# A change to a kernel

A Trainium2 kernel in raw Bass. Each change is traced through the code before it is run; then its result is given, and at the end why.

## The inputs

From the reference program:

~~~python
D_MODEL = 1024
BATCH = 1
SEQ = 256
DEPTH = 2
CHUNK = 64
N_META = 16
ROPE_THETA = 10000.0
EPS = 1e-6
A_HEADS = 4
A_DK = 128
A_DV = 128
A_CONV = 4
B_HEADS = 4
B_DH = 128
IDX_HEADS = 8
IDX_DIM = 64
TOPK_MAX = 256
TOPK_DIV = 4
Q_BLOCK = 64
D_FF = 2816
FFN_CONV = 3
A_WIDTH = A_HEADS * A_DV
B_WIDTH = B_HEADS * B_DH
IN_SPLITS = (A_HEADS * A_DK, A_HEADS * A_DK, A_WIDTH, A_WIDTH, A_HEADS, A_HEADS,
             B_WIDTH, B_DH, B_DH, IDX_HEADS * IDX_DIM, IDX_DIM, IDX_HEADS)
IN_COLS = sum(IN_SPLITS)
SPLIT_POINTS = tuple(int(c) for c in np.cumsum(IN_SPLITS)[:-1])
BLOCK = 128
A_HEADS_2 = 8
A_HEAD_DIM = 64
A_WIDTH_2 = A_HEADS_2 * A_HEAD_DIM
DILATED = ((128, 1), (512, 4), (2048, 16))
B_WIDTH_2 = D_MODEL - A_WIDTH_2
SCONV_WIDTH = 3
IN_SPLITS_2 = (A_WIDTH_2, A_WIDTH_2, A_WIDTH_2, B_WIDTH_2, B_WIDTH_2, B_WIDTH_2)
IN_WIDTH = sum(IN_SPLITS_2)
RET_HEADS = 4
RET_KDIM = D_MODEL // RET_HEADS
RET_VDIM = 2 * D_MODEL // RET_HEADS
RET_CHUNK = 128
def setup_inputs(seed=0):
    out = dict(first_inputs(seed))
    for name, value in second_inputs(seed + 1).items():
        if name != "x":
            out[name + "_2"] = value
    return out
def setup_inputs(seed=0):
    import zlib
    import numpy as np
    out = dict(_drawn_inputs(seed))
    spreads = {}
    factors = {'a_out_norm': 3.113,
     'q_norm': 5.896,
     'k_norm': 7.864,
     'even_q_gain_2': 8.0,
     'even_k_gain_2': 8.0,
     'odd_norm_2': 3.732,
     'ret_gn_gain_2': 7.271,
     'ffn_norm_2': 3.486}
    for name, (base, spread) in spreads.items():
        noise = np.random.default_rng([zlib.crc32(name.encode()), seed]).standard_normal(out[name].shape)
        drawn = base * np.exp(spread * noise) if base else spread * noise
        out[name] = __import__('jax').numpy.asarray(drawn.astype(out[name].dtype))
    for name, factor in factors.items():
        out[name] = (out[name] * factor).astype(out[name].dtype)
    return out
~~~

## The kernel

This version passes the check below. Parts that the changes do not touch are left out, as marked.

~~~python
import math
from contextlib import ExitStack
import numpy as np
import concourse.bass as bass
from concourse import mybir
F32 = mybir.dt.float32
F32R = mybir.dt.float32r
ACT = mybir.ActivationFunctionType
ALU = mybir.AluOpType
AX = mybir.AxisListType.X
ds = bass.ds
P = 128
# ... lines 13 to 65 left out
    put("cols", col)
    put("half", (p[:, None] // 64 == p[None, :] // 64))
    def angles(dim, n_tok):
        inv = (1.0 / (f(10000.0) ** (np.arange(0, dim, 2, dtype=f) / f(dim)))).astype(f)
        return (np.arange(n_tok, dtype=f)[:, None] * inv[None, :]).astype(f)
    for name, dim in (("a", P), ("i", IDX_DIM)):
        ang = angles(dim, T)
        rows = p % (dim // 2)
        put("cos_" + name, np.cos(ang).T[rows])
        sign = np.where(p % dim < dim // 2, -1.0, 1.0)
        put("sin_" + name, sign[:, None] * np.sin(ang).T[rows])
    for l in UPPER:
        s, c = p[:, None], p[None, :]
        put(f"level{l}", (s >> (l + 1) == c >> (l + 1)) & ((c >> l) % 2 == 1) & ((s >> l) % 2 == 0))
    put("upto", p[:, None] <= p[None, :])
    q = np.arange(SEQ).reshape(2, P).T
    limit = (q // CHUNK + 1) * CHUNK
    barred = np.where(np.arange(SEQ)[None, None, :] < limit[:, :, None], 0.0, INVALID)
    put("barred0", barred[:, 0, 0:P])
    put("barred1", barred[:, 1, :])
    first, first_at = np.concatenate(parts, 1), dict(at)
    parts.clear()
    at.clear()
    t, s = np.arange(SEQ)[:, None], np.arange(SEQ)[None, :]
    back = t - s
    count = sum(((back >= 0) & (back % d == 0) & (back // d <= w // d)).astype(f) for w, d in ((128, 1), (512, 4), (2048, 16)))
    put("count", count.reshape(2, P, SEQ).transpose(1, 0, 2))
    put("unseen", np.where(count > 0, 0.0, -BIG).reshape(2, P, SEQ).transpose(1, 0, 2))
    half = P
    inv = (f(10000.0) ** (-np.arange(half, dtype=f) / f(half))).astype(f)
    ang = (np.arange(SEQ, dtype=f)[:, None] * inv[None, :]).astype(f)
    put("cos_r", np.cos(ang).T)
    put("sin_r", np.sin(ang).T)
    for h in range(4):
        log_g = np.log1p(-(2.0 ** (-5.0 - h)))
        dec = np.where(back >= 0, np.exp(log_g * np.maximum(back, 0)), 0.0) * 256 ** -0.5
        dec = dec.T.reshape(2, P, SEQ)
        put(f"decay{h}", np.concatenate([dec[0], dec[1][:, P:]], 1))
    second = np.concatenate(parts, 1)
    return {"arrays": {"c1": first, "c2": second}, "places": (first_at, at, first.shape[1], second.shape[1])}
def plan_aux(jobs):
    place, used, q = {}, [0] * 4, 0
    for job in jobs:
        n, names = job[1:] if isinstance(job, tuple) else (1, [job])
        step = len(names) // 4
        for name in names:
            used[q % 4] += 1
            place[name] = (q % 4, used[q % 4], step)
            q += 1
        for b in range(4):
            used[b] += (n - 1) * step
    return place, used
class Own:
    def __init__(self, eng, sem):
        self.eng, self.sem, self.base, self.n = eng, sem, 0, 0
    def done(self, ins):
        ins.then_inc(self.sem, 1)
        self.n += 1
        return self.n
    def wait(self, n=None):
        self.eng.wait_ge(self.sem, self.base + (self.n if n is None else n))
JOBS = (
    ["ms1", "ssq", "ssk", "ta", "sik", "gc", "gb0", "gb1", "tv"]
    + ["kk0", "qk0", "kk1", "qk1"] + ["gb2", "kk2", "qk2"]
# ... lines 130 to 136 stand in the diff
PLACE, AUX_PER = plan_aux(JOBS)
IX_HEADS = (
    tuple(tuple(range(e, IDX_HEADS, 2)) for e in range(2)),
    tuple((4 * (e // 2) + e % 2, 4 * (e // 2) + e % 2 + 2) for e in range(4)),
)
JOBS2 = (
    ["ems"] + [f"eq{c}" for c in range(4)] + ["e00", "e01"] + [f"e1{e}" for e in range(4)] + [f"et0{g}" for g in range(2)]
    + [f"et1{g}{b}" for g in range(2) for b in range(2)] + ["ev0", "ev1", "emf", "oms"]
    + [f"os{h}" for h in range(4)] + [f"oo{h}{e}" for h in range(4) for e in range(2)]
    + [f"ow{h}" for h in range(4)] + ["omf"]
)
PLACE.update(plan_aux(JOBS2)[0])
PER = {
    "panel_in": 16 * M_LAYER, "whi": 4 * M_LAYER, "wlo": 4 * M_LAYER, "whi_used": 2 * M_LAYER, "panel_done": 2 * M_LAYER,
    "lin_read": R_LAYER, "ab_in": 16, "iab": 1,
    "sq": DC, "rstd": 2, "n": 2 * DC, "nh": DC, "nl": DC,
    "conv": 12, "silu": 3, "sq_heads": 2, "sq_att": 1, "sq_ik": 1, "rn": 2, "roots": 2, "stored_q": 16, "roots_q": 16, "stored_k": 16, "roots_k": 16, "qk_unit": 2, "att_unit": 3,
    "sp_in": 1, "sp_ln": 1, "gt": 2, "eg": 4, "dec": 3, "kdx": 1, "qe": 1,
    "rates_out": 3 * 16, "rates_in": 3 * 16, "rates_exp": 1, "rope_cos": 4, "rope_sin": 4, "swapped": 2 * 4 * 16, "keys_crossed": 2 * 16, "queries_crossed": 2 * 16, "rope": 4, "score": 6, "ml": 2 * len(UPPER), "mt_out": 3 * 16, "mt_in": 3 * 16, "solved": 1, "bt_out": 2 * 16, "b_out": 3 * 16, "x_back": 2 * 16, "a_back": 3 * 16,
    "nmx": 3, "soft": 2, "pn": 3, "ob_h": 3, "sqo": 3, "rno": 4, "oa": 4, "oa_h": 4, "oa_l": 4,
    "gates": 12, "y": 8, "yh": 4, "yl": 4,
    "tap": 2 * 11, "gate_silu": 2 * 11, "ah": 2 * 11, "al": 2 * 11,
    "act_own": 0, "dve_own": 0,
}
PER["act_own"] = 4
PER["dve_own"] = 158
SECOND = ("xh", "xl", "sqs", "xg", "xgs", "ufirst", "c2_in", "sq2", "rstd2", "n2", "nh2", "nl2", "raw2", "esq", "ern", "eunit", "enmx", "esoft", "epn", "eob_h", "egh", "econv",
          "eb_h", "eb_l", "oraw", "orot", "osc", "osq", "osum", "ovar", "ogate", "og_h", "og_l", "tap2", "silu2", "conv2", "ah2", "al2")
def bf(ap, axis, shape):
    return ap.unsqueeze(axis).to_broadcast(shape)
def build(nc, a, places, out):
    ctx = ExitStack()
    consts_at1, consts_at2, n1, n2 = places
    with ctx:
        sem = {name: ctx.enter_context(nc.semaphore(name)) for name in PER if name not in ("panel_in", "lin_read")}
        for name in ("ident_in", "gain_in", "x_in0", "x_in1", "x_in2", "x_in3", "ones_in", "tables_in", "rates_loaded", "zeroed", "blank", "scratch", "gains_in", "gains2_in", "par_in", "stored", "cleared", "pe_stood", "dve_stood", *SECOND):
            sem[name] = ctx.enter_context(nc.semaphore(name))
        panel_in = [ctx.enter_context(nc.semaphore(f"panel_in{i}")) for i in range(4)]
        lin_read = [ctx.enter_context(nc.semaphore(f"lin_read{i}")) for i in range(4)]
        aux_full = [ctx.enter_context(nc.semaphore(f"aux_full{i}")) for i in range(4)]
        aux_read = [ctx.enter_context(nc.semaphore(f"aux_read{i}")) for i in range(4)]
        lin = [ctx.enter_context(nc.psum_tensor(f"lin{i}", [P, 512], F32)) for i in range(4)]
        aux = [ctx.enter_context(nc.psum_tensor(f"aux{i}", [P, 512], F32)) for i in range(4)]
        base = nc.sbuf_usable_end - nc.sbuf_bytes_remaining
        base = (base + 63) // 64 * 64
        def tile(name, shape, at, dt=F32):
            size = 4 * int(np.prod(shape[1:]))
            assert at % 32 == 0 and at + size <= nc.sbuf_usable_end, (name, at + size - nc.sbuf_usable_end)
            return nc.alloc_sbuf_tensor_at(name, shape, dt, offset=at), (at + size + 31) // 32 * 32
        hT, o = tile("hT", [P, DC, T], base)
        nH, o = tile("nH", [P, DC, T], o, F32R)
        nL, o = tile("nL", [P, DC, T], o, F32R)
        stage, o = tile("stage", [P, 2, DC, PANEL], o)
        wH, o = tile("wH", [P, 2, DC, PANEL], o, F32R)
        wL, o = tile("wL", [P, 2, DC, PANEL], o, F32R)
        c1, o = tile("c1", [P, n1], o)
        par, o = tile("par", [P, 2 * DEPTH, 2 * P], o)
        rates, o = tile("rates", [P, DEPTH, 8], o)
        parL, o = tile("parL", [P, 2 * P + 8], o)
        o = (o + 63) // 64 * 64
        arena = o
        def const(name, n, parts=P):
            return c1[0:parts, consts_at1[name]:consts_at1[name] + n]
        ident, ones = const("ident", P), const("ones", P)
# ... lines 201 to 428 left out
        def multiply(pe, m, s, rnd, groups, width, start=True, stop=True, banks=lin, late=None, behind_first=False, rows_=P, between=None):
# ... lines 430 to 441 left out
            if between:
                between()
# ... lines 444 to 532 left out
        def _(sp):
# ... lines 534 to 550 left out
            def layer(l):
# ... lines 552 to 584 left out
                def gate(i, s):
                    load(sp, m0 + M_GATE + i, s, whole(w_gate, l, DC, i * 512 + s * PANEL))
# ... lines 587 to 602 left out
                gate(0, 0)
# ... lines 604 to 606 left out
                gate(0, 1)
# ... lines 608 to 622 left out
                gate(1, 0)
                gate(1, 1)
# ... lines 625 to 627 left out
                with sp.Fori(2, 4) as i:
                    for s in range(2):
                        gate(i, s)
# ... lines 631 to 738 left out
        def _(pe):
# ... lines 740 to 760 left out
            def layer(l):
# ... lines 762 to 815 left out
                def gate(i, slots=(0, 1), between=None):
                    for s in slots:
                        multiply(pe, m0 + M_GATE + i, s, r0 + R_GATE + i, halves(s, nH[:, :, ts], nL[:, :, ts]), w_ts, between=between)
# ... lines 819 to 859 left out
                                    t.then_inc(filled(f"ix{j}{e}"), 1)
                def below(level):
                    for b in (1, 2):
                        if level > UPPER[0]:
                            pe.wait_ge(*read(f"X{b}_{level - 1}", l))
                        else:
                            pe.wait_ge(sem["x_back"], at("x_back", l, 32))
                        pe.wait_ge(sem["ml"], at("ml", l, 2 * (level - UPPER[0]) + b))
                    name, last = f"Y_{level}", level == UPPER[-1]
                    ps = begin(name, l)
                    for h in range(4):
                        for b in (1, 2):
                            if last:
                                to, rows_ = ps[HALF:P, (4 * (b - 1) + h) * HALF:(4 * (b - 1) + h + 1) * HALF], slice(0, HALF)
                            else:
                                to, rows_ = ps[half_rows(b), h * HALF:(h + 1) * HALF], slice(0, P)
                            t = mm(to, ML[b][rows_, h, 0:HALF], first_halves(X[b], level)[rows_, h])
                    t.then_inc(filled(name), 1)
                    if last:
                        for b in (1, 2):
                            ps = begin(f"T{b}_{level}", l)
                            for h in range(4):
                                t = nc.tensor.transpose(ps[:, h * P:(h + 1) * P], X[b][:, h, :], ident)
                            t.then_inc(filled(f"T{b}_{level}"), 1)
                    elif level > UPPER[0]:
                        ps = begin(f"T_{level}", l)
                        for h in range(4):
                            for b in (1, 2):
                                for g in range(2):
                                    p0 = (b - 1) * HALF + 32 * g
                                    t = mm(ps[p0:p0 + 32, h * P:(h + 1) * P], X[b][:, h, 64 * g + 32:64 * g + 64], ident)
                        t.then_inc(filled(f"T_{level}"), 1)
                def joined(level):
                    pe.wait_ge(*read(f"Y_{level}", l))
                    if level < UPPER[-1]:
                        pe.wait_ge(*(read(f"T_{level}", l) if level > UPPER[0] else (sem["a_back"], at("a_back", l, 48))))
                        ps = [begin(f"X{b}_{level}", l) for b in (1, 2)]
                        for h in range(4):
                            for b in (1, 2):
                                t = mm(ps[b - 1][:, h * HALF:(h + 1) * HALF], late_rows[half_rows(b), h, :], Y[half_rows(b), 0, h, :])
                                if h == 3:
                                    t.then_inc(filled(f"X{b}_{level}"), 1)
                        return
                    for b in (1, 2):
                        pe.wait_ge(*read(f"T{b}_{level}", l))
                        ps = begin(f"A{b}", l)
                        for h in range(4):
                            t = mm(ps[0:HALF, h * HALF:(h + 1) * HALF], Y[HALF:P, b - 1, h, :], A[b][HALF:P, h, HALF:P])
                        t.then_inc(filled(f"A{b}"), 1)
                gate(0, [0])
                index_products(0)
                index_products(1)
                gate(0, [1])
                pe.wait_ge(sem["sq_att"], at("sq_att", l, 1))
                for h, name in enumerate([f"sbq{h}" for h in range(4)] + ["sbk"]):
                    mm(begin(name, l)[:, 0:T], ones, sq_att[:, h, :]).then_inc(filled(name), 1)
                below(4)
                for b in range(3):
                    n = TB[b][1]
                    for name, off in ((f"kt{b}", 4), (f"vt{b}", 8)):
                        ps = begin(name, l)
                        if off == 8 and b == 0:
                            pe.wait_ge(sem["silu"], at("silu", l, 3))
                        for h in range(4):
# ... lines 924 to 933 stand in the diff
                        ps = begin("s0", l)
                        for h in range(4):
                            t = mm(ps[0:META, h * META:(h + 1) * META], rawT[:, 16 + h, 0:META], bkr[:, 0:META])
                        t.then_inc(filled("s0"), 1)
                        return
                    for h in range(4):
                        name = f"s{'abcd'[h]}{j}"
                        mm(begin(name, l)[:, 0:KEYS[j]], rawT[:, 16 + h, tok(j)], bkr[:, 0:KEYS[j]]).then_inc(filled(name), 1)
                def state_seen(b):
                    pe.wait_ge(*read(f"dS{b - 1}", l))
                    ps = begin(f"kS{b}", l)
                    for h in range(4):
                        t = mm(ps[:, h * P:(h + 1) * P], cT[:, 4 + h, tok(b)], S[:, h, :])
                    t.then_inc(filled(f"kS{b}"), 1)
                def new_values(b):
                    n = TB[b][1]
                    rhs = R if b else vt[0:n, 0]
                    if b:
                        pe.wait_ge(*read(f"kS{b}", l))
                    pe.wait_ge(*(read(f"A{b}", l) if b else (sem["a_back"], at("a_back", l, 48))))
                    ps = begin(f"vn{b}", l)
                    if b == 0:
                        stand(pe, "pe_stood")
                    for h in range(4):
                        t = mm(ps[0:n, h * P:(h + 1) * P], A[b][:, h, :], rhs[:, h, :])
                    t.then_inc(filled(f"vn{b}"), 1)
                def delta_out(b):
                    n = TB[b][1]
                    pe.wait_ge(*read(f"vn{b}", l))
                    if b:
                        pe.wait_ge(sem["qe"], at("qe", l, 1))
                    ps = begin(f"o{b}", l)
                    for h in range(4):
                        if b:
                            mm(ps[:, h * n:(h + 1) * n], S[:, h, :], cT[:, h, tok(b)], True, False)
                        t = mm(ps[:, h * n:(h + 1) * n], vn[0:n, h, :], QD[b][:, h, :], b == 0, True)
                    t.then_inc(filled(f"o{b}"), 1)
                    if b < 2:
                        ps = begin(f"dS{b}", l)
                        for h in range(4):
                            t = mm(ps[:, h * P:(h + 1) * P], kd[0:n, b, h, :], vn[0:n, h, :])
                        t.then_inc(filled(f"dS{b}"), 1)
                def weights_turned(j):
                    pe.wait_ge(sem["pn"], at("pn", l, 1 + j))
                    if j == 0:
                        ps = begin("pt0", l)
                        stand(pe, "pe_stood")
                        for h in range(4):
                            t = nc.tensor.transpose(ps[0:META, h * META:(h + 1) * META], P0[:, h, :], ident[0:META, 0:META])
                        t.then_inc(filled("pt0"), 1)
                        return
                    for b in range(j + 1):
                        name = f"pt{b}_{j}"
                        ps = begin(name, l)
                        for h in range(4):
                            t = nc.tensor.transpose(ps[0:TB[b][1], h * P:(h + 1) * P], Pm[:, h, tok(b)], ident)
                        t.then_inc(filled(name), 1)
                def weighted_values(j, parts=None):
                    parts = parts or tuple(range(j + 1))
                    ps = bank(f"pv{j}") if parts[0] else begin(f"pv{j}", l)
                    if j == 0:
                        pe.wait_ge(*read("pt0", l))
                        mm(ps[:, 0:4 * META], vtok[0:META, 0, :], PT[0:META, 0, 0:4 * META]).then_inc(filled("pv0"), 1)
                        return
                    for b in parts:
                        n = TB[b][1]
                        pe.wait_ge(*read(f"pt{b}_{j}", l))
# ... lines 1001 to 1016 stand in the diff
                scores(2)
                delta_out(1)
                weighted_values(1)
                state_seen(2)
                weights_turned(2)
                new_values(2)
                weighted_values(2, (0,))
                delta_out(2)
                weighted_values(2, (1, 2))
                pe.wait_ge(sem["sqo"], at("sqo", l, 3))
                def squares_of(heads):
                    for h in heads:
                        mm(begin(f"so{h}", l)[:, 0:T], ones, sqo[:, h, :]).then_inc(filled(f"so{h}"), 1)
                squares_of((0, 1))
                gate(3, [1], between=lambda: squares_of((2, 3)))
                pe.wait_ge(*read("pv2", l))
                stand(pe, "pe_stood")
                with pe.Fori(0, 2) as i:
                    for s in range(2):
                        if s:
                            for b in range(4):
                                begin(f"br{b}", l, i)
                        multiply(pe, m0 + M_BRANCH + i, s, r0 + R_BRANCH + i,
                                 [(2 - 2 * br + c, slice(c * P, c * P + P), [(4 * br + k, oH[:, 4 * br + k, ts], oL[:, 4 * br + k, ts]) for k in range(4)])
                                  for br in (1, 0) for c in range(2)], w_ts, banks=[bank(f"br{b}") for b in range(4)] if s else lin,
                                 late=(2, (sem["oa_l"], at("oa_l", l, 4))))
                    for b in range(4):
                        pe.sem_inc(filled(f"br{b}"), 1)
                multiply_first(pe, m0 + M_OUT, r0 + R_OUT, halves(0, nH[:, :, ts], nL[:, :, ts]), w_ts,
                               lambda pair: (sem["yh"], at("yh", l, pair + 1)), lambda pair: (sem["yl"], at("yl", l, pair + 1)), at_once=True)
                multiply(pe, m0 + M_OUT, 1, r0 + R_OUT, halves(1, nH[:, :, ts], nL[:, :, ts]), w_ts, behind_first=True)
                for s in range(2):
                    multiply(pe, m0 + M_OUT + 1, s, r0 + R_OUT + 1, halves(s, nH[:, :, ts], nL[:, :, ts]), w_ts)
                multiply_raw(pe, m0 + M_UP, r0 + R_UP, halves(0, xH[:, :, ts], xL[:, :, ts]), w_ts, 2 * l + 1, lambda: mean_square("ms2", l, 2, ts))
                multiply(pe, m0 + M_UP, 1, r0 + R_UP, halves(1, xH[:, :, us], xL[:, :, us]), w_us, behind_first=True)
                multiply_second(pe, m0 + M_UP + 1, r0 + R_UP + 1, halves(0, nH[:, :, ts], nL[:, :, ts]), w_ts,
                                lambda pair: (sem["nh"], at("nh", l, pair + 5)), lambda pair: (sem["nl"], at("nl", l, pair + 5)))
                multiply(pe, m0 + M_UP + 1, 1, r0 + R_UP + 1, halves(1, nH[:, :, us], nL[:, :, us]), w_us)
                with pe.Fori(2, 11) as i:
                    for s, (cols, w) in enumerate(((ts, w_ts), (us, w_us))):
                        multiply(pe, m0 + M_UP + i, s, r0 + R_UP + i, halves(s, nH[:, :, cols], nL[:, :, cols]), w)
                with pe.Fori(0, 2) as i:
                    for p in range(6):
                        k0, n = DOWN_K[p % 3]
                        pe.wait_ge(sem["al"], at("al", l, k0 + n))
                        multiply(pe, m0 + M_DOWN + 3 * i + p // 2, p % 2, r0 + R_DOWN + i,
                                 [(2 * (p // 3) + c, slice(c * P, c * P + P), [(k, aH[:, k0 + k, 0:w_us], aL[:, k0 + k, 0:w_us]) for k in range(n)])
                                  for c in range(2)], w_us, start=p % 3 == 0, stop=p % 3 == 2)
            for l in range(DEPTH):
                layer(l)
            L = DEPTH
            def multiply_tok(m, s, rnd):
                pe.wait_ge(sem["whi"], 4 * m + 2 * s + 2)
                for j in range(2):
                    pe.wait_ge(lin_read[2 * s + j], rnd)
                    to, rows_ = lin[2 * s + j][:, 0:PANEL], slice(j * P, j * P + P)
                    for k in range(DC):
                        mm(to, nH[:, k, rows_], wH[:, s, k, :], k == 0, False)
                        t = mm(to, nL[:, k, rows_], wH[:, s, k, :], False, False)
                t.then_inc(sem["whi_used"], 1)
                pe.wait_ge(sem["wlo"], 4 * m + 2 * s + 6)
                for j in range(2):
                    for k in range(DC):
                        t = mm(lin[2 * s + j][:, 0:PANEL], nH[:, k, j * P:j * P + P], wL[:, s, k, :], False, k == DC - 1)
# ... lines 1081 to 1231 left out
        def _(act):
# ... lines 1233 to 1271 left out
            def layer(l):
# ... lines 1273 to 1386 left out
                def gate(i):
                    x = rawT[:, 4 * i:4 * i + 4, ts]
                    for b in range(4):
                        act.wait_ge(lin_read[b], r0 + R_GATE + i + 1)
                    f(x, x, Exp, scale=-1.0).then_inc(sem["gates"], 1)
                    act.wait_ge(sem["gates"], at("gates", l, 3 * i + 1))
                    f(x, x, Ln, bias=one_col).then_inc(sem["gates"], 1)
                    act.wait_ge(sem["gates"], at("gates", l, 3 * i + 2))
                    f(x, x, Exp, scale=-1.0).then_inc(sem["gates"], 1)
# ... lines 1396 to 1405 left out
                def below(level):
                    if level < UPPER[-1]:
                        inverse_read(f"Y_{level}", Y[:, 0])
                        if level > UPPER[0]:
                            inverse_read(f"T_{level}", late_rows)
                        return
                    name = f"Y_{level}"
                    act.wait_ge(*full(name, l))
                    f(Y[HALF:P], bank(name)[HALF:P, :].rearrange("p (b h c) -> p b h c", b=2, h=4), Copy).then_inc(emptied(name), 1)
                    for b in (1, 2):
                        inverse_read(f"T{b}_{level}", A[b])
# ... lines 1417 to 1427 left out
                below(4)
# ... lines 1429 to 1433 left out
                below(5)
                gate(0)
                gate_hi(1, [1])
                below(6)
                def new_values(b):
                    n = TB[b][1]
                    act.wait_ge(*full(f"vn{b}", l))
                    f(vn[0:n], bank(f"vn{b}")[0:n, :].rearrange("p (h d) -> p h d", h=4), Copy).then_inc(emptied(f"vn{b}"), 1)
                def delta_out(b):
                    act.wait_ge(sem["qe"], at("qe", l, 1))
                    act.wait_ge(*full(f"o{b}", l))
                    ps = bank(f"o{b}")[:, 0:4 * TB[b][1]].rearrange("p (h c) -> p h c", h=4)
                    f(sqo[:, :, tok(b)], ps, Square).then_inc(sem["sqo"], 1)
                    f(oA[:, :, tok(b)], ps, Copy).then_inc(emptied(f"o{b}"), 1)
# ... lines 1448 to 1454 left out
                def weights_turned(j):
                    for b in range(j + 1):
                        n, w = TB[b][1], 4 * TB[j][1]
                        name = f"pt{b}_{j}" if j else "pt0"
                        act.wait_ge(*full(name, l))
                        f(PT[0:n, b, 0:w], bank(name)[0:n, 0:w], Copy).then_inc(emptied(name), 1)
# ... lines 1461 to 1463 left out
                new_values(0)
                softmax(0)
                gate_hi(2, [0])
                delta_out(0)
                gate(1)
                gate_hi(2, [1])
                weights_turned(0)
                softmax(1)
                new_values(1)
                weighted_values(0)
                weights_turned(1)
                gate(2)
                softmax(2)
                delta_out(1)
                weighted_values(1)
                gate_hi(3, [0])
                weights_turned(2)
                new_values(2)
                delta_out(2)
# ... lines 1483 to 1494 left out
                gate(3)
# ... lines 1496 to 1726 left out
        def _(dve):
# ... lines 1728 to 1759 left out
            def layer(l):
# ... lines 1761 to 1930 left out
                def joined(level):
                    for b in (1, 2):
                        name, x = f"X{b}_{level}", first_halves(X[b], level)
                        dve.wait_ge(*full(name, l))
                        v.tensor_tensor(x, x, bank(name)[:, 0:4 * HALF].rearrange("p (h g n) -> p h g n", h=4, n=1 << level), ALU.subtract).then_inc(emptied(name), 1)
# ... lines 1936 to 1985 left out
                joined(4)
# ... lines 1987 to 1995 left out
                masked(6)
                split_lo(dve, m0 + M_GATE + 2, 0)
                joined(5)
                added(3, queries, tmp4[:, :, :])
                take_eight(1)
                gate_lo(1, [1])
                take_eight(2)
                split_lo(dve, m0 + M_GATE + 2, 1)
                def greatest(j):
                    n = P if j else META
                    if j:
                        own.wait()
                        for h in range(4):
                            name = f"s{'abcd'[h]}{j}"
                            dve.wait_ge(*full(name, l))
                            v.tensor_tensor(Pm[:, h, 0:KEYS[j]], bank(name)[:, 0:KEYS[j]], bias[:, j - 1, 0:KEYS[j]], ALU.add).then_inc(emptied(name), 1)
                        dve.wait_ge(*read(f"sd{j}", l))
                        own.done(v.tensor_reduce(mx[:, j, :], Pm[:, :, 0:KEYS[j]], AX, ALU.max))
                    else:
                        dve.wait_ge(*full("s0", l))
                        own.done(v.tensor_reduce(mx[0:META, 0, :], bank("s0")[0:META, 0:4 * META].rearrange("p (h k) -> p h k", h=4), AX, ALU.max))
                    own.wait()
                    v.tensor_scalar(nmx[0:n, j, :], mx[0:n, j, :], -(P ** -0.5), None, ALU.mult).then_inc(sem["nmx"], 1)
                def inverse_ready(b):
                    dve.wait_ge(*full(f"A{b}", l))
                    x = A[b][0:HALF, :, HALF:P]
                    v.tensor_tensor(x, x, bank(f"A{b}")[0:HALF, 0:4 * HALF].rearrange("p (h c) -> p h c", h=4), ALU.subtract).then_inc(emptied(f"A{b}"), 1)
                def biased():
                    take_eight(2)
                    own.wait()
                    for j in range(2):
                        own.done(v.tensor_scalar(bias[:, j, META:KEYS[j + 1]], work[:, j, 0:(j + 1) * P], 0.5 * (INVALID + TAKEN), -BIG, ALU.is_gt, ALU.mult))
                def normed(j):
                    n, x = (P, Pm[:, :, 0:KEYS[j]]) if j else (META, P0[:, :, :])
                    if j:
                        dve.wait_ge(sem["soft"], at("soft", l, j))
                    else:
                        dve.wait_ge(*read("s0", l))
                    own.done(v.reciprocal(rsm[0:n, j, :], sm[0:n, j, :]))
                    own.wait()
                    v.tensor_tensor(x, x, bf(rsm[0:n, j, :], 2, [n, 4, KEYS[j]]), ALU.mult).then_inc(sem["pn"], 1)
                def out_lo(j):
                    dve.wait_ge(sem["ob_h"], at("ob_h", l, 1 + j))
                    v.tensor_tensor(oL[:, 4:8, tok(j)], bank(f"pv{j}")[:, 0:4 * TB[j][1]].rearrange("p (h c) -> p h c", h=4),
                                    oH[:, 4:8, tok(j)].bitcast(F32), ALU.subtract).then_inc(emptied(f"pv{j}"), 1)
                def state(b):
                    ps = bank(f"dS{b}")
                    dve.wait_ge(*full(f"dS{b}", l))
                    if b == 0:
                        v.tensor_copy(S[:, :, :], ps[:, :].rearrange("p (h d) -> p h d", h=4)).then_inc(emptied("dS0"), 1)
                        return
                    for h in range(4):
                        ins = v.scalar_tensor_tensor(S[:, h, :], S[:, h, :], sdec[:, b, h:h + 1], ps[:, h * P:(h + 1) * P], ALU.mult, ALU.add)
                    ins.then_inc(emptied(f"dS{b}"), 1)
                def unseen_values(b):
                    ps = bank(f"kS{b}")
                    dve.wait_ge(*full(f"kS{b}", l))
                    for h in range(4):
                        ins = v.scalar_tensor_tensor(R[:, h, :], ps[:, h * P:(h + 1) * P], egt[:, b, h:h + 1], vt[:, b, h, :], ALU.mult, ALU.add)
                    ins.then_inc(emptied(f"kS{b}"), 1)
                def gated(b):
                    dve.wait_ge(*read(f"o{b}", l))
                    own.done(v.scalar_tensor_tensor(zT[:, :, tok(b)], oA[:, :, tok(b)], pc(K_ANORM), zT[:, :, tok(b)], ALU.mult, ALU.mult))
                v.tensor_tensor(cT[:, 0:4, :], cT[:, 0:4, :], eg[:, :, :], ALU.mult).then_inc(sem["qe"], 1)
# ... lines 2060 to 2070 stand in the diff
                normed(1)
                out_lo(0)
                gate_lo(3, [0])
                greatest(2)
                gated(0)
                state(1)
                normed(2)
                out_lo(1)
                unseen_values(2)
                gated(1)
                gated(2)
                out_lo(2)
                split_lo(dve, m0 + M_GATE + 3, 1)
                own.wait()
                for two in ((0, 1), (2, 3)):
                    for h in two:
                        dve.wait_ge(sem["rno"], at("rno", l, h + 1))
                        v.tensor_tensor(zT[:, h, :], zT[:, h, :], rno[:, h, :], ALU.mult).then_inc(sem["oa"], 1)
                    for h in two:
                        dve.wait_ge(sem["oa_h"], at("oa_h", l, h + 1))
                        v.tensor_tensor(oL[:, h, :], zT[:, h, :], oH[:, h, :].bitcast(F32), ALU.subtract).then_inc(sem["oa_l"], 1)
                gate_lo(3, [1])
                dve.wait_ge(sem["wlo"], 4 * (m0 + M_BRANCH) + 4)
                for s in range(2):
                    split_lo(dve, m0 + M_BRANCH, s)
                dve.wait_ge(sem["gates"], at("gates", l, 12))
                stand(dve, "dve_stood")
                with dve.Fori(0, 2) as i:
                    for s in range(2):
                        dve.wait_ge(sem["panel_done"], 2 * (m0 + M_BRANCH + i) + s + 3)
                        banks = [bank(f"br{b}") if s else lin[b] for b in range(4)]
                        free = [emptied(f"br{b}") if s else lin_read[b] for b in range(4)]
                        for c in range(2):
                            q = 4 * i + 2 * s + c
                            v.tensor_tensor(yT[:, ds(q, 1), ts], banks[2 + c][:, 0:w_ts].unsqueeze(1), rawT[:, ds(q, 1), ts], ALU.mult).then_inc(free[2 + c], 1)
                            v.tensor_tensor(ytmp[:, c, ts].unsqueeze(1), banks[c][:, 0:w_ts].unsqueeze(1), rawT[:, ds(8 + q, 1), ts], ALU.mult).then_inc(free[c], 1)
                        for c in range(2):
                            q = 4 * i + 2 * s + c
                            dve.wait_ge(*(read(f"br{c}", l, i) if s else (lin_read[c], r0 + R_BRANCH + i + 1)))
                            v.tensor_tensor(yT[:, ds(q, 1), ts], yT[:, ds(q, 1), ts], ytmp[:, c, ts].unsqueeze(1), ALU.add).then_inc(sem["y"], 1)
                        split_lo(dve, m0 + M_BRANCH + i + 1, s)
                        two = ds(4 * i + 2 * s, 2)
                        dve.wait_ge(sem["yh"], at("yh", l, 2 * i + s + 1))
                        v.tensor_tensor(nL[:, two, ts], yT[:, two, ts], nH[:, two, ts].bitcast(F32), ALU.subtract).then_inc(sem["yl"], 1)
                with dve.Fori(0, 2) as i:
                    for s in range(2):
                        dve.wait_ge(sem["panel_done"], 2 * (m0 + M_OUT + i) + s + 3)
                        for c in range(2):
                            x = hT[:, ds(4 * i + 2 * s + c, 1), ts]
                            v.tensor_tensor(x, x, lin[2 * s + c][:, 0:w_ts].unsqueeze(1), ALU.add).then_inc(lin_read[2 * s + c], 1)
                        split_lo(dve, m0 + M_OUT + i + 1, s)
                        for c in range(2):
                            dve.wait_ge(lin_read[2 * s + c], r0 + R_OUT + i + 1)
                        raw_lo(xL[:, :, ts], xH[:, :, ts], ts, 4 * (2 * l + 1) + 2 * i + s + 1, par[:, l, :], K_NORM2, 4 * i + 2 * s)
                def gate_scaled():
                    dve.wait_ge(sem["panel_done"], 2 * (m0 + M_UP) + 3)
                    for c in range(2):
                        v.tensor_tensor(xg[:, c, 0:w_ts], lin[c][:, 0:w_ts], rs[:, ts], ALU.mult).then_inc(lin_read[c], 1)
                norm(l, 2, K_NORM2, ts, gate_scaled)
                dve.wait_ge(sem["panel_done"], 2 * (m0 + M_UP) + 4)
                for c in range(2):
                    v.tensor_tensor(av[:, c, 0:w_us], lin[2 + c][:, 0:w_us], rs[:, us], ALU.mult).then_inc(lin_read[2 + c], 1)
                n0 = own.n
                def up(i, first):
# ... lines 2135 to 2514 left out
~~~

## The check

Each version is built for the chip and then run in the instruction-level simulator with its race detector on. The run must end, and the outputs must be finite and agree with the reference within bounds. A version can fail by a data race, a semaphore race, a deadlock, NaN or inf, wrong values, a read of memory that it has not written, or a refusal by the build. The simulator fills memory that was never written with NaN and refuses most reads of bytes that still belong to an earlier tile.

## Change 1, to the kernel above

~~~diff
--- before.py
+++ after.py
@@ -130,7 +130,7 @@
     + [f"ix0{e}" for e in range(2)] + [f"ix1{e}" for e in range(4)]
     + [f"sbq{h}" for h in range(4)] + ["sbk"] + ["Y_4"] + [x for b in range(3) for x in (f"kt{b}", f"vt{b}")]
     + ["X1_4", "X2_4", "Y_5", "T_5", "X1_5", "X2_5", "Y_6", "T1_6", "T2_6", "vn0", "s0"]
-    + ["o0", "dS0"] + [f"s{h}1" for h in "abcd"] + ["A1", "A2", "kS1", "pt0", "vn1", "pv0"] + [f"pt{b}_1" for b in range(2)]
+    + ["o0", "dS0", "A1", "A2"] + [f"s{h}1" for h in "abcd"] + ["kS1", "pt0", "vn1", "pv0"] + [f"pt{b}_1" for b in range(2)]
     + [f"s{h}2" for h in "abcd"] + ["o1", "dS1", "pv1", "kS2"] + [f"pt{b}_2" for b in range(3)] + ["vn2", "pv2", "o2"]
     + [f"so{h}" for h in range(4)] + [("loop", 2, [f"br{b}" for b in range(4)])] + ["ms2"]
 )
@@ -924,10 +924,8 @@
                             t = nc.tensor.transpose(ps[0:n, h * P:(h + 1) * P], cT[:, off + h, tok(b)], ident)
                         t.then_inc(filled(name), 1)
                 joined(4)
-                gate(1, [0])
-                below(5)
-                gate(1, [1])
-                joined(5)
+                gate(1, [0], between=lambda: below(5))
+                gate(1, [1], between=lambda: joined(5))
                 def scores(j):
                     if j == 0:
                         pe.wait_ge(sem["rope"], at("rope", l, 4))
@@ -1001,16 +999,18 @@
                         t = mm(ps[:, :], vtok[0:n, b, :], PT[0:n, b, :], b == 0, b == j)
                     if parts[-1] == j:
                         t.then_inc(filled(f"pv{j}"), 1)
-                gate(2, [0])
-                below(6)
-                new_values(0)
-                scores(0)
-                gate(2, [1], between=lambda: delta_out(0))
+                def last_level():
+                    below(6)
+                    new_values(0)
+                def first_state():
+                    scores(0)
+                    delta_out(0)
+                gate(2, [0], between=last_level)
+                gate(2, [1], between=first_state)
+                joined(6)
                 scores(1)
-                joined(6)
                 state_seen(1)
-                weights_turned(0)
-                gate(3, [0])
+                gate(3, [0], between=lambda: weights_turned(0))
                 new_values(1)
                 weighted_values(0)
                 weights_turned(1)
@@ -2060,11 +2060,11 @@
                 greatest(0)
                 biased()
                 state(0)
+                inverse_ready(1)
+                inverse_ready(2)
                 greatest(1)
                 normed(0)
                 gate_lo(2, [0])
-                inverse_ready(1)
-                inverse_ready(2)
                 unseen_values(1)
                 split_lo(dve, m0 + M_GATE + 3, 0)
                 gate_lo(2, [1])
~~~

### Trace

1. Hunks in order.
   - JOBS: `A1`, `A2` move from behind `sa1..sd1` to behind `dS0`. This changes the aux bank or fill number of six jobs.
   - PE `gate(1, …)`: `below(5)` and `joined(5)` become `between` callbacks of the slot 0 and slot 1 panels.
   - PE `gate(2, …)` and `gate(3, …)`: `below(6)` and `new_values(0)` go inside gate(2) slot 0. `scores(0)` and `delta_out(0)` go inside gate(2) slot 1. `joined(6)` goes before `scores(1)`, and `weights_turned(0)` goes inside gate(3) slot 0.
   - DVE: `inverse_ready(1)` and `(2)` move from behind `gate_lo(2, [0])` to behind `state(0)`. They touch `A[b]` and the banks of A1 and A2.

2. Does PE begin jobs in JOBS order? The new PE order is joined(4): X1_4, X2_4; below(5): Y_5, T_5; joined(5): X1_5, X2_5; below(6): Y_6, T1_6, T2_6; vn0; s0; o0, dS0; A1, A2; sa1..sd1; kS1; pt0; vn1; pv0; pt0_1, pt1_1. The list reads `["o0", "dS0", "A1", "A2"]`, the four scores, then `["kS1", "pt0", "vn1", "pv0"]`. The two agree entry by entry. The job total is unchanged, so later places and AUX_PER stand.

3. Predecessor in the same bank is four jobs back.
   - Y_5←kt2, T_5←vt2, X1_5←X1_4, X2_5←X2_4.
   - Y_6←Y_5, T1_6←T_5, T2_6←X1_5, vn0←X2_5.
   - s0←Y_6, o0←T1_6, dS0←T2_6, A1←vn0, A2←s0.
   - sa1←o0, sb1←dS0, sc1←A1, sd1←A2, kS1←sa1, pt0←sb1, vn1←sc1, pv0←sd1.

   Each reader of a predecessor has to be reachable before PE's wait for it.

4. Can `between` damage the open sums? The callback fills aux banks only, while the panel accumulates in `lin`. The skill page on PSUM limits a `first_mm` clear to the one bank it writes, so lin's bits stay. The body of `multiply` is left out, but the unchanged `gate(3, [1], between=lambda: squares_of((2, 3)))` calls `begin` from the same hook, and each new call passes one slot, so a callback runs once.

5. Gate(1) slot 0: can `below(5)` block it? It needs `read(X{b}_4)` from DVE `joined(4)`, and `ml` up to 4. `masked(6)` stands visibly before `joined(5)`; the place of `masked(5)` is left out. If a DVE wait on gate(1) slot 0's panel_done stood before it, the new nesting would close a cycle, but no printed line shows this. On ACT, five lines between below(4) and below(5) are left out. PE's below(5) only fills Y_5 and T_5, so the panel can finish without ACT having read them.

6. Gate(1) slot 1 now holds `joined(5)`: it waits for `read("Y_5")` and `read("T_5")`. ACT performs both in `below(5)`, ahead of `gate(0)` and `gate_hi(1, [1])`. DVE runs `split_lo(dve, m0 + M_GATE + 2, 0)` before its own `joined(5)`. If that split wants gate(1) slot 0 complete, PE has completed it before slot 1. X1_4 and X2_4 are emptied by DVE `joined(4)`, earlier. `split_lo(…+2, 1)` and `gate_lo(1, [1])` come after DVE `joined(5)`, which X1_5 and X2_5 feed from inside slot 1. No cycle.

7. Gate(2) slot 0: `below(6)` needs DVE `joined(5)`, which precedes every DVE line that could want gate(1) slot 1 or gate(2). Next, vn0 needs X2_5 emptied, by the same `joined(5)`, and T1_6 needs T_5, by ACT. `a_back` is a DMA count from before. The low half of the panel needs the split made before `joined(5)`. ACT `below(6)` and `new_values(0)` read what was filled inside, behind `gate_hi(1, [1])`, whose panel PE has finished.

8. Does the early `below(6)` lose a wait? Formerly gate(2) slot 0's wlo wait stood ahead of it. That split is earlier on DVE than `joined(5)`, and `read(X{b}_5)` counts completions of joined(5) operations. The operands X, ML, A and vt have their own waits: `ml`, `a_back`, and vt0 through vt2's bank (vt0 is four back). Nothing is left bare in what is printed.

9. Gate(2) slot 1: its high half precedes `scores(0)` now. Could ACT need s0 before it can give whi for this panel? ACT's order is gate_hi(1,[1]), below(6), new_values(0), softmax(0), gate_hi(2,[0]). In the passing kernel gate(2) slot 0 completes on PE before Y_6 exists, and ACT cannot pass below(6) before Y_6. So gate_hi(2,[0]) cannot produce that panel's high part; it serves the following panel. By the same pairing gate_hi(1,[1]) serves gate(2) slot 1, ahead of softmax(0). The function's body is left out; the pairing is inferred from order. `lin_read` for banks 2 and 3 comes from `gate_lo(1, [1])`, before `greatest(0)`.

10. Inside it: s0 needs Y_6 emptied (ACT); o0 needs T1_6 and `read("vn0")` (ACT new_values(0)); dS0 needs T2_6. None depends on softmax(0). The low half uses `split_lo(…+2, 1)`, before `greatest(0)`.

11. `joined(6)`: A1 wants vn0 emptied; A2 wants s0 emptied, done in ACT softmax(0) (its body is left out; `normed(0)` waits for `read("s0")`). Softmax(0) needs `nmx` from DVE `greatest(0)`, whose s0 is filled. Then DVE runs biased, `state(0)` (dS0 filled), and inverse_ready(1), (2), waiting for A1 and A2. PE reaches both without needing anything later on DVE. This closes.

12. What of the old DVE position? With A1 now sc1's predecessor, `begin("sc1")` waits for `emptied("A1")`. `greatest(1)` needs sc1, so inverse_ready has to precede greatest(1). The diff places it so. sa1 needs o0 emptied by ACT `delta_out(0)`, behind `gate_hi(2, [0])` and `qe`, both reachable. sb1 needs state(0), already issued.

13. Races on `A[b]`: inverse_ready rewrites `A[b][0:HALF, :, HALF:P]` sooner. Its source waits for `full(A{b})`, whose matmul follows PE's `read(T{b}_6)`, so ACT's write is complete. That matmul reads rows `HALF:P`, disjoint. `new_values(1)` waits for `read("A1")`. Delaying greatest(1) moves Pm writes later than before, with PE readers of Pm later still. The `own` count is untouched, since inverse_ready increments aux_read.

14. Gate(3) slot 0: the high half needs `gate_lo(2, [0])`, after `normed(0)`, and gate_hi(2,[0]) on ACT. The callback needs `pn` 1 from normed(0), and sb1 emptied by greatest(1); both precede. The low half needs `split_lo(…+3, 0)` after `unseen_values(1)`, whose kS1 was filled by `state_seen(1)` before this gate. It closes. ACT `weights_turned(0)` sits behind `gate(1)` and `gate_hi(2, [1])`, which want work PE has finished. vn1 needs sc1, pv0 needs sd1, both emptied in greatest(1). pt0_1 needs kS1 emptied; pt1_1 needs pt0 read by ACT before softmax(1).

15. `stand(pe, "pe_stood")` now runs inside open lin sums, in new_values(0) and weights_turned(0). Its body is left out. The number and order of its calls are unchanged. A stall on PE does not touch lin contents, and no other engine writes lin before the panel is done.

16. Semaphore ambiguity: each bank alternates fill and empty, because `begin` waits for the predecessor's emptying. A1 in vn0's bank and sc1 in A1's keep that chain, so another job's increment cannot meet these waits early.

17. Weighing: no printed line closes a cycle or leaves an access unordered. The riskiest new dependency is sc1 and sd1 behind A1 and A2; the moved `inverse_ready(1)` and `inverse_ready(2)` ahead of `greatest(1)` close it. The residue is left-out lines around masked(5), gate_hi and `stand`; a deadlock there would be the first alternative. The forecast is a pass.

Verdict before the run: it passes the check (chance of passing: 85 in 100).

### Result

The version passed the check.

## Why change 1 passed

A near version deadlocked:

~~~text
DeadlockException: Deadlock detected!
simulate(): machine quiescent with 38 timeline(s) still parked — deadlock:
  core 0 I-10990: parked on SemWait { wait: SyncWait { sync_type: semaphore, id: 235, ant_name: Some("aux_full2"), wait_mode: sem_ge_imm, wait_value: Some(14), wait_reg: None }, receive_overhead_ns: 8 }
  core 0 I-14393: parked on SemWait { wait: SyncWait { sync_type: semaphore, id: 236, ant_name: Some("aux_full3"), wait_mode: sem_ge_imm, wait_value: Some(13), wait_reg: None }, receive_overhead_ns: 7 }
[cut]
~~~

From that version to this one:

~~~diff
--- before.py
+++ after.py
@@ -2061,9 +2061,9 @@
                 biased()
                 state(0)
+                inverse_ready(1)
+                inverse_ready(2)
                 greatest(1)
                 normed(0)
                 gate_lo(2, [0])
-                inverse_ready(1)
-                inverse_ready(2)
                 unseen_values(1)
                 split_lo(dve, m0 + M_GATE + 3, 0)
~~~

The place most easily broken is the aux bank that A1 shares with sc1. Counted through `JOBS` from 0, A1 is job 47 and sc1 job 51. Both fall in bank 3, as fills 12 and 13. PE's `begin("sc1", l)` therefore has to wait until A1's bank is emptied. Only DVE's `inverse_ready(1)` empties it, and `greatest(1)` waits for sc1 to be full. So `inverse_ready(1)` must precede `greatest(1)` on DVE, and in this version it does, right behind `state(0)`. `inverse_ready(2)` does the same for A2 (job 48) and sd1 (job 52), both in bank 0.

The near version keeps both calls behind `gate_lo(2, [0])`. DVE then stops in `greatest(1)` at sc1's fill, PE cannot begin sc1, and `inverse_ready(1)` is never reached. The message fits in the first layer. `aux_full3` at 13 is sc1's fill. `aux_full2` at 14 is pt0, job 54 in bank 2, which ACT awaits in `weights_turned(0)` and PE would fill later. The message names no engines, so these owners are likely, by count.

The deciding rule is that a bank is filled again only after its previous job is emptied, so reads on one in-order engine must follow the fill order in each bank. The body of `begin` is left out; the rule is inferred from its use, and the near version's deadlock fits it. PE reaches A1 and A2 first, because `joined(6)` precedes `scores(1)`.

The trace in hindsight. The forecast was right. Step 12 decided it: `begin("sc1")` waits for `emptied("A1")`, so `inverse_ready` has to precede `greatest(1)`. The near version's deadlock confirms exactly that. The four-back pairs of step 3 recount correctly, from Y_5←kt2 to pv0←sd1. Steps 5, 9 and 15 rested on left-out lines: the place of `masked(5)`, the body of `gate_hi` and the body of `stand`. Step 4 took the `between` hook of `multiply` partly from its existing use, and step 11 inferred the reader of s0 inside softmax(0). The passing run settles these doubts for the simulator: no wait there closes a cycle. Behaviour on a chip is not run.

To carry over. When jobs are reordered over rotating PSUM banks, recompute each job's predecessor in its bank, and check that the engine emptying that predecessor does so before it waits for the new job's fill.
